# A change to a kernel

A Trainium2 kernel in raw Bass. Each change is traced through the code before it is run; then its result is given, and at the end why.

## The inputs

From the reference program:

~~~python
D_MODEL = 1024
BATCH = 1
SEQ = 512
DEPTH = 1
GRID_W = 64
CTX_LEN = 256
N_Q_HEADS = 8
N_KV_HEADS = 2
HEAD_DIM = 64
GROUP = N_Q_HEADS // N_KV_HEADS
ATTN_DIM = N_Q_HEADS * HEAD_DIM
KV_DIM = N_KV_HEADS * HEAD_DIM
CONV_DIM = D_MODEL - ATTN_DIM
MIX_DIM = ATTN_DIM + CONV_DIM
CONV_K = 3
OFF_K = ATTN_DIM
OFF_V = OFF_K + KV_DIM
OFF_B = OFF_V + KV_DIM
OFF_C = OFF_B + CONV_DIM
OFF_U = OFF_C + CONV_DIM
MIX_IN_DIM = OFF_U + CONV_DIM
D_FF = 2816
N_MOD = 9
ROPE_THETA = 10000.0
Q_BLOCK = 128
ATTN_SCALE = HEAD_DIM ** -0.5
EPS = 1e-6
D_MIX = D_MODEL
RET_HEADS = 4
RET_WIDTH = D_MIX // 2
RET_DK = RET_WIDTH // RET_HEADS
RET_DV = RET_WIDTH // RET_HEADS
GLA_HEADS = 4
GLA_WIDTH = D_MIX - RET_WIDTH
GLA_DV = GLA_WIDTH // GLA_HEADS
GLA_DK = GLA_DV // 2
GLA_RANK = 16
GLA_GATE_NORM = 16.0
CHUNK = 64
ROPE_BASE = 10000.0
N_KEYS = 128
N_EXPERTS = N_KEYS * N_KEYS
PEER_HEADS = 8
PEER_TOPK = 16
PEER_DQ = 256
PEER_BLOCK = 128
N_MOD_2 = 6
IN_COLS = sum(IN_SIZES)
def setup_inputs(seed=0):
    out = dict(first_inputs(seed))
    for name, value in second_inputs(seed + 1).items():
        if name != "x":
            out[name + "_2"] = value
    return out
def setup_inputs(seed=0):
    import zlib
    import numpy as np
    out = dict(_drawn_inputs(seed))
    spreads = {}
    factors = {'norm_ffn1': 4.836,
     'q_norm': 8.0,
     'k_norm': 8.0,
     'attn_out_norm': 3.888,
     'conv_out_norm': 3.896,
     'norm_ffn2': 5.283,
     'norm1_w_2': 5.11,
     'norm2_w_2': 4.561,
     'gla_gk_bias_f_2': 7.121,
     'gla_gk_bias_b_2': 7.716,
     'norm_f_w_2': 2.837}
    for name, (base, spread) in spreads.items():
        noise = np.random.default_rng([zlib.crc32(name.encode()), seed]).standard_normal(out[name].shape)
        drawn = base * np.exp(spread * noise) if base else spread * noise
        out[name] = __import__('jax').numpy.asarray(drawn.astype(out[name].dtype))
    for name, factor in factors.items():
        out[name] = (out[name] * factor).astype(out[name].dtype)
    return out
~~~

## The kernel

This version passes the check below. Parts that the changes do not touch are left out, as marked.

~~~python
from contextlib import ExitStack
import concourse.bass as bass
import numpy as np
from concourse import mybir
F32 = mybir.dt.float32
F32R = mybir.dt.float32r
U32 = mybir.dt.uint32
I32 = mybir.dt.int32
ALU = mybir.AluOpType
ACT = mybir.ActivationFunctionType
AX_X = mybir.AxisListType.X
ds = bass.ds
P = 128
D = 1024
KD = D // P
T = 512
C = 256
TC = T + C
HALF = TC // 2
FF = 2816
FT = FF // P
EPS = 1e-6
W_RING = 4
TILE = KD * P
SLOT = 4096
# ... lines 26 to 34 stand in the diff
CHUNK = 64
NCH = T // CHUNK
GATE_NORM = 16.0
PEER_H, PEER_K, N_KEYS = 8, 16, 128
SLOTS = PEER_H * PEER_K
RING = 8
CREDIT = 2
UNIT = {}
# ... lines 43 to 49 left out
    UNIT[_name] = _at
# ... lines 51 to 64 left out
TILE_FREE = [0] * W_RING + TILE_END[:-W_RING]
# ... lines 66 to 77 left out
N_BIAS = ADA_TILES + MOD_TILES
CONST = {}
# ... lines 80 to 86 stand in the diff
N_DX, N_DC = 896, 640
N_DIST = T + N_DC
# ... lines 89 to 93 left out
def constants():
    t = np.zeros((P, N_CONST), np.float32)
    def put(name, value):
        at, n = CONST[name]
        t[:, at:at + n] = value
    p = np.arange(P)
    put("ident", np.eye(P))
    put("ones", 1.0)
    put("blk64", (p[:, None] // 64 == p[None, :] // 64) / 64)
    pairs, halves = np.zeros((P, P)), np.zeros((P, P))
    pairs[p[0::2] + 1, p[0::2]], pairs[p[0::2], p[0::2] + 1] = -1.0, 1.0
    halves[p[:64] + 64, p[:64]], halves[p[:64], p[:64] + 64] = -1.0, 1.0
    put("swap_pairs", pairs)
    put("swap_halves", halves)
    for kv in range(KV_HEADS):
        put(f"dup{kv}", p[:, None] == kv * 64 + p[None, :] % 64)
    same = p[:, None] // CHUNK == p[None, :] // CHUNK
    put("causal_f", same & (p[:, None] <= p[None, :]))
    put("causal_b", same & (p[:, None] >= p[None, :]))
    reset = np.ones(TC)
# ... lines 114 to 119 stand in the diff
        put(f"mean{n}", 1.0 / n)
    tok, rope = np.arange(T), []
    for name, dim, place in (("pairs", HD, (p % 64) // 2), ("halves", 128, p % 64)):
        n = dim // 4
        inv = (np.float32(10000.0) ** (-np.arange(n, dtype=np.float32) / n)).astype(np.float32)
        ang = np.concatenate([(tok // 64).astype(np.float32)[:, None] * inv,
                              (tok % 64).astype(np.float32)[:, None] * inv], 1).T
# ... lines 127 to 132 stand in the diff
            return ctx.enter_context(nc.sbuf_tensor(name, [parts, cols], dt))
        def sb_split(name, cols):
# ... lines 135 to 138 left out
        def sem(name):
            return ctx.enter_context(nc.semaphore(name))
        acc = pb("acc", [P, 4, 512])
        mod_ps = pb("mod_ps", [P, 512])
        sums = pb("sums", [P, 2, 512])
        misc = pb("misc", [P, 512])
        cst = sb("cst", N_CONST)
# ... lines 146 to 148 left out
        modw = sb("modw", 2 * TILE)
        arena, arena_parts = sb_split("arena", 17148)
        vec = sb("vec", 256)
        cond = sb("cond", 32)
        mods = sb("mods", 2 * N_BIAS)
# ... lines 154 to 157 left out
        tmp = sb("tmp", TC)
        rows1, rows2 = tmp[:, 0:P], tmp[:, P:2 * P]
        logs = tmp
# ... lines 161 to 167 stand in the diff
        def v_(name, j=0, n=1):
            at = ROWS[name][0] + j
            return vec[:, at:at + n]
        ident, ones = c_("ident"), c_("ones")
# ... lines 172 to 176 left out
        hi512r, lo512r = (hid_parts[:, KD * TC * i:KD * TC * i + KD * T].rearrange("p (j t) -> p j t", j=KD) for i in range(2))
# ... lines 178 to 184 stand in the diff
        hgate = halfg[:, :].rearrange("p (n k c) -> p n k c", n=2, k=KD)
        sq = squares[:, :].rearrange("p (s t) -> p s t", s=2)
        def ar(at, *shape):
            n = int(np.prod(shape))
            v = arena[:, at:at + n]
            if len(shape) == 2:
                return v.rearrange("p (a b) -> p a b", a=shape[0])
            if len(shape) == 3:
                return v.rearrange("p (a b c) -> p a b c", a=shape[0], b=shape[1])
            return v
        def hi(at, *shape):
            n = int(np.prod(shape))
            v = hid[:, at:at + n]
            if len(shape) == 2:
                return v.rearrange("p (a b) -> p a b", a=shape[0])
# ... lines 200 to 207 stand in the diff
        sg = squares[:, 0:1024].rearrange("p (s t) -> p s t", s=2)
        qT, kT = ar(0, 4, T), ar(2048, TC)
        kdup, vtok = ar(2816, 2, TC), ar(4352, 6, P)
# ... lines 211 to 221 left out
        DX, DC = hi(3072, 2, N_DX), hi(4864, 2, N_DC)
# ... lines 223 to 246 left out
        stage = [pm(1232 + 16 * i, 16).bitcast(U32) for i in range(2)]
# ... lines 248 to 250 left out
        tok_loaded, tok2_loaded = sem("tok_loaded"), sem("tok2_loaded")
        const_loaded, vec_loaded = sem("const_loaded"), sem("vec_loaded")
        dist_loaded, keys_loaded = sem("dist_loaded"), sem("keys_loaded")
        w_loaded = [sem(f"w_loaded{i}") for i in range(W_RING)]
# ... lines 255 to 264 stand in the diff
        sq_ready, sq_used, rstd_ready = sem("sq_ready"), sem("sq_used"), sem("rstd_ready")
        h_scaled, h_ready, x1_ready = sem("h_scaled"), sem("h_ready"), sem("x1_ready")
        silu_ready = sem("silu_ready")
        dve_step, act_step = sem("dve_step"), sem("act_step")
        normed = sem("normed")
        copied = sem("copied")
        negmax_ready, exp_ready, prob_ready = sem("negmax_ready"), sem("exp_ready"), sem("prob_ready")
        probT_ready, probT_act, probT_dve = sem("probT_ready"), sem("probT_act"), sem("probT_dve")
        o_ready, o_copied = sem("o_ready"), sem("o_copied")
        mods_ready, conv_ready = sem("mods_ready"), sem("conv_ready")
        pairs_loaded, halves_loaded = sem("pairs_loaded"), sem("halves_loaded")
        decay_abs, decay_exp, la_ready, ln_ready = sem("decay_abs"), sem("decay_exp"), sem("la_ready"), sem("ln_ready")
        dist_arg, dist_exp, dist_done = sem("dist_arg"), sem("dist_exp"), sem("dist_done")
        gla_arg, gla_exp, gla_kd, gla_qk = sem("gla_arg"), sem("gla_exp"), sem("gla_kd"), sem("gla_qk")
        gla_states, gla_o = sem("gla_states"), sem("gla_o")
        rowsrc_ready, tile_read, tile_done = sem("rowsrc_ready"), sem("tile_read"), sem("tile_done")
        down_loaded = [sem(f"down_loaded{i}") for i in range(RING)]
        up_loaded = [sem(f"up_loaded{i}") for i in range(RING)]
# ... lines 283 to 292 left out
        def pairs(eng, steps, body, first=0):
            for s in range(first):
                body(s // 2, s % 2)
            if steps // 2 > first // 2:
                with eng.Fori(first // 2, steps // 2) as i:
                    for p in range(2):
                        body(i, p)
            if steps % 2:
                body(steps // 2, 0)
        def emptied(eng, u):
            eng.wait_ge(acc_free[u % 2], u // 2 + CREDIT)
        @block.tensor
        def _(pe):
            n = Tally()
            for p in range(2):
                pe.sem_inc(acc_free[p], 1)
# ... lines 309 to 311 left out
            def product(o, w, x, k, last):
                return nc.tensor.matmul(o, w, x, start=(k == 0), stop=(k == last))
            def stat(tiles, t, weights):
                for j in range(tiles):
# ... lines 316 to 321 left out
                    else:
                        for hf in range(2):
                            mm = product(sums[:, hf, 0:HALF], weights, sq[:, s, hf * HALF:(hf + 1) * HALF], j, tiles - 1)
# ... lines 325 to 336 stand in the diff
                nc.tensor.matmul(o, wh, low, start=False, stop=False)
                return nc.tensor.matmul(o, wl, high, start=False, stop=last)
# ... lines 339 to 349 left out
            nc.tensor.transpose(misc[:, 0:N_ROWS], rows1[0:N_ROWS, :], ident[0:N_ROWS, 0:N_ROWS])
            nc.tensor.transpose(misc[:, 128:128 + N_BIAS], rows2[0:N_BIAS, :],
# ... lines 352 to 368 stand in the diff
                        b = 2 * (u0 % 2)
                        pe.wait_ge(acc_free[u0 % 2], i * halves + (u0 // 2 + 1))
                        for m in range(2):
                            s = s0 + 2 * sub + m
                            if hf == 0:
                                pe.wait_ge(w_ready, i * 4 + (s + 1))
                            for k in range(KD):
                                if isinstance(i, int) and q == 0 and m == 0:
                                    pe.wait_ge(h_ready, h_before + k + 1)
# ... lines 378 to 394 stand in the diff
                    for hf in range(halves):
                        u0 = base + p * halves + hf
                        b = 2 * (u0 % 2)
                        pe.wait_ge(acc_free[u0 % 2], i * halves + (u0 // 2 + 1))
                        for f in range(FT):
# ... lines 400 to 411 stand in the diff
                for hf in range(halves):
                    for i, k in enumerate(order):
                        if arriving and hf == 0:
# ... lines 415 to 492 left out
            stat(4, T, c_("mean512"))
            for t in range(KD):
# ... lines 495 to 501 stand in the diff
                to_features(UNIT["tokens2"] + r, tok2[:, r, :])
            stat(KD, T, c_("mean1024"))
            stat(KD, TC, c_("mean1024"))
# ... lines 505 to 564 left out
            for d in range(2):
                base = UNIT[f"gla{d}"]
# ... lines 567 to 593 left out
                def gla_out(h):
                    emptied(pe, base + 5 + h)
                    for r in range(4):
                        nc.tensor.matmul(banks[h][:, r * P:(r + 1) * P], gv[:, r, h * P:(h + 1) * P],
                                         gP[:, h % 2, r * P:(r + 1) * P], start=(d == 0 and r == 0), stop=False,
                                         skip_group_check=True)
# ... lines 600 to 666 left out
                    nc.tensor.matmul(acc[:, b + hf, :], c_("zero"), cst[:, 0:512], start=True, stop=False, skip_group_check=True)
# ... lines 668 to 677 left out
                    mm = nc.tensor.matmul(acc[:, b + hf, :], c_("zero"), cst[:, 0:512], start=False, stop=True, skip_group_check=True)
                mm.then_inc(tile_done, 1)
        @block.scalar
        def _(act):
# ... lines 682 to 693 left out
            def halves(o):
# ... lines 695 to 709 left out
            def shift(norm, high, low, tile, t, stage):
                act.wait_ge(mods_ready, stage)
# ... lines 712 to 721 left out
            def ahead(s):
                s += W_RING
                if s < N_TILES:
# ... lines 725 to 762 stand in the diff
            for name in ("q_norm", "k_norm"):
                for hf in range(2):
                    at = ROWS[name][0]
                    act.dma_start(rows1[at:at + 1, hf * 64:(hf + 1) * 64], a[name]).then_inc(vec_loaded, 16)
            act.dma_start(rows2[0:ADA_TILES, :], flat(a["b_ada"]).rearrange("(r q) -> r q", q=P)).then_inc(vec_loaded, 16)
            act.dma_start(rows2[ADA_TILES:N_BIAS, :], flat(a["b_mod_2"]).rearrange("(r q) -> r q", q=P)).then_inc(vec_loaded, 16)
            act.dma_start(dec[:, 0:4], a["ret_decay_f_2"].to_broadcast([P, 4])).then_inc(vec_loaded, 16)
            act.dma_start(dec[:, 4:8], a["ret_decay_b_2"].to_broadcast([P, 4])).then_inc(vec_loaded, 16)
# ... lines 771 to 776 stand in the diff
                run(x_[:, :, r * P:(r + 1) * P], wide(b).rearrange("p (j t) -> p j t", j=KD), ACT.Copy).then_inc(acc_free[u % 2], 1)
            act.wait_ge(vec_ready, 1)
            for blk, pair in enumerate((("c", "c_ctx"), ("c_2", "c_ctx_2"))):
                for w, name in enumerate(pair):
                    run(cnd[:, blk, :, w], v_(name, 0, KD), ACT.Silu).then_inc(cond_ready, 1)
# ... lines 782 to 785 left out
            run(dec[:, 16:24], dec[:, 8:16], ACT.Exp, scale=-1.0).then_inc(decay_exp, 1)
# ... lines 787 to 796 stand in the diff
            shift(1, hi768r, lo768, 3 * KD, TC, 2)
            def take(name, t, o, func=ACT.Copy, cols=T):
# ... lines 799 to 831 left out
            for step in range(32 + 4):
# ... lines 833 to 847 left out
                if step >= 7 and (step - 7) % 4 == 0 or step == 35:
# ... lines 849 to 851 left out
                    run(mixT[rows, h // 2, :], misc[rows, :], ACT.Copy).then_inc(o_copied, 1)
# ... lines 853 to 862 left out
            def behind(name):
                s = TILE_OF[name]
                for j in range(KD - W_RING):
                    ahead(s + j)
# ... lines 867 to 873 stand in the diff
                emptied(act, UNIT["tokens2"])
                emptied(act, UNIT["tokens2"] + 1)
# ... lines 876 to 939 left out
            for d in range(2):
                base = UNIT[f"gla{d}"]
# ... lines 942 to 1012 left out
            for t in range(4):
                first = t * PEER_H
# ... lines 1015 to 1021 left out
        def _(dve):
# ... lines 1023 to 1031 left out
            def free(ins, u):
                ins.then_inc(acc_free[u % 2], 1)
            def wide(b, cols=1024):
                return acc[:, b:b + 2, :].rearrange("p a n -> p (a n)")[:, 0:cols]
            def halves(o):
# ... lines 1037 to 1040 left out
            def scale(norm, high, low, part, t, tile):
                kinds = ((0, 0, T), (1, T, TC))[:1 if t == T else 2]
                for j in range(KD + 1):
                    if j < KD:
                        for c, lo, up_to in kinds:
                            ins = V.scalar_tensor_tensor(low[:, j, lo:up_to], x_[:, j, lo:up_to], gain[:, norm, j, c:c + 1], rstd[:, lo:up_to],
                                                         ALU.mult, ALU.mult)
                        ins.then_inc(h_scaled, 1)
                    if j >= 1:
                        dve.wait_ge(h_high, 8 * norm + j)
                        for c, lo, up_to in kinds:
                            ins = V.scalar_tensor_tensor(part[:, j - 1, lo:up_to], low[:, j - 1, lo:up_to],
                                                         mod[:, tile + j - 1, c:c + 1], high[:, j - 1, lo:up_to], ALU.add, ALU.subtract)
                        ins.then_inc(h_ready, 1)
            def low_of(part, y, high, j, count):
# ... lines 1056 to 1065 stand in the diff
                for norm, name, tile in gain_of:
                    ins = V.scalar_tensor_tensor(gain[:, norm], mod[:, tile:tile + KD, :], 1.0,
                                                 v_(name, 0, KD).unsqueeze(2).to_broadcast([P, KD, 2]), ALU.add, ALU.mult)
                for ffn, tile in half_of:
# ... lines 1070 to 1108 stand in the diff
                        u0 = base + p * sides + hf
                        dve.wait_ge(acc_ready, i * 2 * sides + (u0 + 1))
                        at, b = 0, 2 * (u0 % 2)
                        parts = [(0, 0, T)] if sides == 1 else [(0, 0, HALF)] if hf == 0 else [(0, HALF, T), (1, T, TC)]
                        for kind, lo, hi_ in parts:
                            x1 = resid[:, ds(i * 2 * TC + (p * TC + lo), hi_ - lo)]
                            ins = V.scalar_tensor_tensor(x1, acc[:, b, at:at + hi_ - lo],
                                                         halfg[:, ds(i * 4 + (16 * ffn + 2 * p + kind), 1)], x1,
# ... lines 1117 to 1124 stand in the diff
                b = unit(u)
                free(V.tensor_copy(x_[:, :, r * P:(r + 1) * P], wide(b).rearrange("p (j t) -> p j t", j=KD)), u)
            dve.wait_ge(vec_turned, 1)
            V.tensor_copy(vec[:, 0:N_ROWS], misc[:, 0:N_ROWS])
            V.tensor_copy(vec[:, 128:128 + N_BIAS], misc[:, 128:128 + N_BIAS]).then_inc(vec_ready, 1)
# ... lines 1130 to 1135 stand in the diff
            dve.wait_ge(decay_exp, 1)
            z, s_, s2, series, least = (dec[:, 16 + 8 * i:24 + 8 * i] for i in range(5))
            link(V.tensor_scalar(s2, z, 2.0, None, ALU.add))
# ... lines 1139 to 1142 left out
            for odd in range(17, 1, -2):
                link(V.scalar_tensor_tensor(series, series, 1.0 / odd, s2, ALU.add, ALU.mult))
            link(V.scalar_tensor_tensor(series, series, 1.0, s_, ALU.add, ALU.mult))
            link(V.tensor_scalar(least, dec[:, 0:8], 0.0, None, ALU.min))
# ... lines 1147 to 1156 stand in the diff
            b = unit(u)
            free(V.tensor_copy(halves(sq[:, 0, :]), acc[:, b:b + 2, 0:HALF]), u)
# ... lines 1159 to 1165 left out
            for t in range(5):
                width, dst = (T, qT[:, t, :]) if t < 4 else (TC, kT)
# ... lines 1168 to 1193 left out
            for step in range(32 + 3):
# ... lines 1195 to 1206 left out
                if step >= 3:
# ... lines 1208 to 1211 left out
                    V.tensor_copy(probT[:, (u // 4) % 2, 3:6, (u % 4) * P:(u % 4 + 1) * P],
                                  sums[:, 1, 0:HALF].rearrange("p (r n) -> p r n", r=3)).then_inc(probT_dve, 1)
# ... lines 1214 to 1218 left out
            def gated_residual(name, gate_tile):
                for j in range(KD):
                    u = UNIT[name] + j
                    b = unit(u)
                    free(V.scalar_tensor_tensor(x_[:, j, 0:T], acc[:, b, :], mod[:, gate_tile + j, 0:1], x_[:, j, 0:T],
                                                ALU.mult, ALU.add), u)
# ... lines 1225 to 1231 stand in the diff
            for r in range(2):
# ... lines 1233 to 1261 left out
            def distances(h):
                x1 = DX[:, h % 2, :]
# ... lines 1264 to 1293 left out
            for d in range(2):
                base = UNIT[f"gla{d}"]
# ... lines 1296 to 1300 left out
                else:
                    link(ins)
                    for pr in range(2):
                        G4 = chunks(gG[:, pr, 0:T])
                        ins = V.tensor_tensor(chunks(gE[:, pr, 0:T]), G4[:, :, CHUNK - 1:CHUNK].to_broadcast([P, NCH, CHUNK]), G4, ALU.subtract)
                    link(ins)
                    for pr in range(2):
                        ins = V.tensor_tensor(gE[:, pr, 0:T], gE[:, pr, 0:T], la[:, d, pr, 0:T], ALU.add)
# ... lines 1309 to 1313 left out
                    V.scalar_tensor_tensor(gqz[:, h, :], gq[:, h // 2, :], c_("head_rows")[:, h % 2:h % 2 + 1], e[:, h // 2, 0:T],
                                           ALU.mult, ALU.mult).then_inc(gla_qk, 1)
# ... lines 1316 to 1319 left out
                for pr in range(2):
                    if d == 0:
                        G4 = chunks(gG[:, pr, 0:T])
                        V.tensor_tensor(chunks(gE[:, pr, 0:T]), G4[:, :, CHUNK - 1:CHUNK].to_broadcast([P, NCH, CHUNK]), G4, ALU.subtract)
                        ins = V.tensor_tensor(gE[:, pr, T:TC], gG[:, pr, TC - 1:TC].to_broadcast([P, C]), gG[:, pr, T:TC], ALU.subtract)
                    else:
                        ins = V.tensor_tensor(gE[:, pr, :], gG[:, pr, :], la[:, d, pr, :], ALU.subtract)
# ... lines 1327 to 1336 left out
                for pr in range(2):
                    u = base + 3 + pr
                    b = unit(u)
                    for i in range(NCH - 1):
                        c = order[i]
                        ins = V.scalar_tensor_tensor(gS[:, pr, order[i + 1], :], gS[:, pr, c, :], gla_decay[:, pr, c:c + 1],
# ... lines 1343 to 1379 left out
            def topk(i):
                done = [0]
                def step(ins):
                    done[0] += 1
                    ins.then_inc(topk_step, 1)
                    dve.wait_ge(topk_step, i * TOPK_STEPS + done[0])
                    dve.sem_inc(dve_go, 1)
# ... lines 1387 to 1415 left out
                for m in range(2):
                    half = pick[:, 16 * m:16 * m + 16, :]
                    ins = V.tensor_tensor(half, half, key_no[:, 16 * m:16 * m + 16].unsqueeze(1).to_broadcast([P, 16, 16]), ALU.mult)
# ... lines 1419 to 1434 left out
            def weights(i):
# ... lines 1436 to 1507 left out
        def _(sp):
            sp.sem_inc(tile_read, CREDIT)
            def features(w):
                return w.rearrange("(k p) n -> p k n", p=P)
            def tile_load(s, w, col, cols=P, free=None):
                if free is None:
                    free = TILE_FREE[s]
# ... lines 1515 to 1521 left out
            def ffn_in(name, w, halves):
                s0 = TILE_OF[name]
                def step(i):
                    for f in range(2):
                        for m in range(2):
                            s = s0 + 2 * f + m
                            free = TILE_FREE[s] if isinstance(i, int) else i * 2 * halves + (UNIT[name] + (f - 1) * halves)
                            tile_load(s, w, i * 256 + (f * P + m * FF), free=free)
                step(0)
                with sp.Fori(1, FT // 2) as i:
                    step(i)
            def ffn_out(name, w, units):
                def step(i, p):
                    it = i * 2 + p
                    if isinstance(i, int):
                        sp.wait_ge(acc_ready, UNIT[name])
                    else:
                        sp.wait_ge(acc_ready, it * units + (UNIT[name] - units))
                    for m in range(2):
                        f = slice(11 * m, 11 * m + 11)
                        sp.dma_start(Wf[:, p, f, :], w.rearrange("(f p) n -> p f n", p=P)[:, f, ds(it * P, P)]).then_inc(f_loaded[p], 16)
                pairs(sp, 8, step, first=2)
            for r in range(4):
                sp.dma_start(tok[:, r, :], a["x"][0][r * P:(r + 1) * P, :]).then_inc(tok_loaded, 16)
            for r in range(2):
                sp.dma_start(tok[:, 4 + r, :], a["ctx"][0][r * P:(r + 1) * P, :]).then_inc(tok_loaded, 16)
            for name in ("c", "c_ctx", "norm_ffn1", "norm_mix", "attn_out_norm", "conv_out_norm", "norm_ffn2",
                         "final_norm", "c_2", "c_ctx_2", "norm1_w_2", "norm2_w_2", "norm_f_w_2",
# ... lines 1550 to 1559 stand in the diff
            sp.wait_ge(acc_ready, UNIT["rope_q"])
            sp.dma_start(hid[:, 0:2 * T], a["rope"][:, 0:2 * T]).then_inc(pairs_loaded, 16)
            stage_load("mix_out", a["w_mix_out"][0])
            sp.wait_ge(acc_ready, UNIT["ffn2_in"])
            for r in range(2):
                sp.dma_start(tok2[:, r, :], a["ctx_2"][0][r * P:(r + 1) * P, :]).then_inc(tok2_loaded, 16)
# ... lines 1566 to 1568 left out
            sp.wait_ge(acc_ready, UNIT["rope_r"])
            sp.dma_start(hid[:, 1152:1152 + 2 * T], a["rope"][:, 2 * T:4 * T]).then_inc(halves_loaded, 16)
            sp.dma_start(dist, a["dist"]).then_inc(dist_loaded, 16)
            stage_load("w_out", a["w_out_2"][0])
            sp.wait_ge(acc_ready, UNIT["w_out"] + 1)
# ... lines 1574 to 1577 left out
            for t in range(4):
                sp.wait_ge(fin_ready, t + 1)
                sp.dma_start(out[0][t * P:(t + 1) * P, :], fin).then_inc(out_stored, 16)
            sp.wait_ge(out_stored, 4 * 16)
def kernel(**inputs):
    import concourse.bacc as bacc
# ... lines 1584 to 1590 stand in the diff
    out = nc.dram_tensor("out", (1, T, D), F32, kind="ExternalOutput").ap()
# ... lines 1592 to 1594 left out
~~~

## The check

Each version is built for the chip and then run in the instruction-level simulator with its race detector on. The run must end, and the outputs must be finite and agree with the reference within bounds. A version can fail by a data race, a semaphore race, a deadlock, NaN or inf, wrong values, a read of memory that it has not written, or a refusal by the build. The simulator fills memory that was never written with NaN and refuses most reads of bytes that still belong to an earlier tile.

## Change 1, to the kernel above

~~~diff
--- before.py
+++ after.py
@@ -26,9 +26,13 @@
 FIRST_MODS = 2 * KD
 ADA_TILES = 9 * KD
 MOD_TILES = 6 * KD
-ADA_LATER, MOD_PER_SLOT = ADA_TILES - FIRST_MODS, (5, 4)
-MOD_LOOPS = ((0, 2, 2), (2, 5, 1))
-N_LATER = ADA_LATER + MOD_TILES
+MOD_COLS = 4 * P
+ADA_GROUPS, MOD_GROUPS = ADA_TILES * P // MOD_COLS, MOD_TILES * P // MOD_COLS
+N_GROUPS = ADA_GROUPS + MOD_GROUPS
+FIRST_GROUPS = FIRST_MODS * P // MOD_COLS
+FIRST_HALVES = 2 * FIRST_GROUPS
+ADA_STEPS = (ADA_GROUPS - FIRST_GROUPS) // 2
+OUT_HALVES = FIRST_HALVES + 2 * FT
 HEADS, KV_HEADS, HD = 8, 2, 64
 RET_SCALE = 128 ** -0.5
 GLA_SCALE = 64 ** -0.5
@@ -80,7 +84,7 @@
 _at = 0
 for _name, _n in (("ident", P), ("ones", P), ("blk64", P), ("swap_pairs", P), ("swap_halves", P),
                   ("dup0", P), ("dup1", P), ("causal_f", P), ("causal_b", P), ("chunk_reset", TC),
-                  ("head_rows", 2), ("iota16", 16), ("eps", 1), ("zero", P), ("mean1024", P), ("mean512", P), ("mean128", P)):
+                  ("head_rows", 2), ("sel", 2), ("iota16", 16), ("eps", 1), ("zero", P), ("mean1024", P), ("mean512", P), ("mean128", P)):
     CONST[_name] = (_at, _n)
     _at += _n
 N_CONST = _at
@@ -114,6 +118,7 @@
     reset[0:T:CHUNK], reset[T] = 0.0, 0.0
     put("chunk_reset", reset[None, :])
     put("head_rows", np.stack([p < 64, p >= 64], 1) * GLA_SCALE)
+    put("sel", np.stack([p % 32 == 0, p % 32 == 1], 1))
     put("iota16", np.arange(16)[None, :])
     put("eps", EPS)
     for n in (1024, 512, 128):
@@ -127,6 +132,12 @@
         rope += [np.cos(ang)[place], np.sin(ang)[place]]
     dist = np.arange(N_DIST)[None, :] - 384 - p[:, None]
     return {"const": t, "dist": dist.astype(np.float32), "rope": np.concatenate(rope, 1).astype(np.float32)}
+def grouped(inputs):
+    out = {}
+    for name in ("w_ada", "w_mod_2"):
+        w = np.asarray(inputs[name])
+        out[name] = w.reshape(KD, P, -1, MOD_COLS).transpose(2, 1, 0, 3).reshape(-1, P, KD * MOD_COLS)
+    return out
 def build(nc, a, out):
     with ExitStack() as ctx:
         def sb(name, cols, dt=F32, parts=P):
@@ -161,7 +172,7 @@
         dec = sb("dec", 80)
         gkup = sb("gkup", 2 * 256, parts=32)
         small = sb("small", 24)
-        partials = sb("partials", 2 * 2 * P)
+        modrows = sb("modrows", MOD_COLS)
         def c_(name, parts=P):
             at, n = CONST[name]
             return cst[0:parts, at:at + n]
@@ -178,7 +189,7 @@
         Wlor, Whir = (wring_parts[:, SLOT * i:SLOT * (i + 1)].rearrange("p (s k n) -> p s k n", s=W_RING, k=KD) for i in range(2))
         mix_hir, mixTr, y_hir, yTr = (arena_parts[:, at:at + KD * T].rearrange("p (j t) -> p j t", j=KD) for at in (0, 11272, 4096, 0))
         Wf = wring[:, :].rearrange("p (s n) -> p s n", s=2)[:, :, 0:FT * P].rearrange("p s (f n) -> p s f n", f=FT)
-        Mw = modw[:, 0:2048].rearrange("p (s k n) -> p s k n", s=2, k=KD)
+        Mw = modw[:, 0:2048].rearrange("p (k n) -> p k n", k=4)
         cnd = cond[:, :].rearrange("p (b k c) -> p b k c", b=2, k=KD)
         mod = mods[:, :].rearrange("p (t c) -> p t c", c=2)
         gain = gains[:, :].rearrange("p (n k c) -> p n k c", n=5, k=KD)
@@ -200,8 +211,7 @@
             if len(shape) == 3:
                 return v.rearrange("p (a b c) -> p a b c", a=shape[0], b=shape[1])
             return v
-        Mfirst = [hi(2048 * i, KD, 256) for i in range(6)] + [ar(6144 + 2048 * i, KD, 256) for i in range(2)]
-        partial = partials[:, :].rearrange("p (s c n) -> p s c n", s=2, c=2)
+        Mfirst = [hi(2048 * i, 4, MOD_COLS) for i in range(6)] + [ar(6144 + 2048 * i, 4, MOD_COLS) for i in range(2)]
         tok = ar(0, 6, D)
         tok2 = ar(11264, 2, D)
         ff768, ff512 = ar(0, FT, TC), ar(0, FT, T)
@@ -255,10 +265,10 @@
         w_high, w_ready = sem("w_high"), sem("w_ready")
         f_loaded = [sem(f"f_loaded{i}") for i in range(2)]
         h_high, y_high, y_ready = sem("h_high"), sem("y_high"), sem("y_ready")
-        mod_loaded = [sem(f"mod_loaded{i}") for i in range(2)]
-        first_loaded = [sem(f"first_loaded{i}") for i in range(8)]
-        first_used, mod_step, pool_go = sem("first_used"), sem("mod_step"), sem("pool_go")
-        partial_ready, partial_used = sem("partial_ready"), sem("partial_used")
+        mod_loaded = sem("mod_loaded")
+        first_loaded = [sem(f"first_loaded{i}") for i in range(FIRST_HALVES)]
+        pool_go = sem("pool_go")
+        mod_half_done, modrows_ready, mod_turned = sem("mod_half_done"), sem("modrows_ready"), sem("mod_turned")
         acc_ready = sem("acc_ready")
         acc_free = [sem(f"acc_free{i}") for i in range(2)]
         rows_zeroed, vec_turned, vec_ready, cond_ready = sem("rows_zeroed"), sem("vec_turned"), sem("vec_ready"), sem("cond_ready")
@@ -325,12 +335,24 @@
                     mm.then_inc(sq_used, 1)
                     n.sq += 1
                 n.job += 1
-            def mod_sum(p, m, column, conds=2):
-                pe.wait_ge(partial_ready, m + 1)
-                n_cols = 2 // conds
-                for c in range(conds):
-                    mm = nc.tensor.matmul(mod_ps[:, ds(column + c, n_cols)], partial[:, p, c, :], ones[:, 0:n_cols], start=True, stop=True)
-                mm.then_inc(partial_used, 1)
+            def mod_half(o, weights, blk, half):
+                for j in range(4):
+                    mm = nc.tensor.matmul(o[32 * j:32 * j + 2, :], cnd[:, blk, 4 * half + j, :], weights[:, j, :],
+                                          start=(half == 0), stop=(half == 1), skip_group_check=True)
+                mm.then_inc(mod_half_done, 1)
+            def mod_turn(group):
+                pe.wait_ge(modrows_ready, group + 1)
+                for t in range(4):
+                    mm = nc.tensor.matmul(mod_ps[:, ds(group * 8 + 2 * t, 2)], modrows[:, t * P:(t + 1) * P], c_("sel"), start=True, stop=True)
+                mm.then_inc(mod_turned, 1)
+            def mod_later(half, group, blk, landed, first=False):
+                if half == 0:
+                    if first:
+                        pe.wait_ge(modrows_ready, group)
+                    else:
+                        mod_turn(group - 1)
+                pe.wait_ge(mod_loaded, landed)
+                mod_half(misc, Mw, blk, half)
             def split_product(o, s, k, cols, high, low, first, last):
                 wh, wl = Whir[:, s, k, 0:cols], Wlor[:, s, k, 0:cols]
                 nc.tensor.matmul(o, wh, high, start=first, stop=False)
@@ -352,17 +374,22 @@
                                 ident[0:N_BIAS, 0:N_BIAS]).then_inc(vec_turned, 1)
             stat(KD, TC, c_("mean1024"))
             pe.wait_ge(cond_ready, 4)
-            for i in range(8):
-                pe.wait_ge(first_loaded[i], 16)
-                for t in range(2):
-                    for k in range(KD):
-                        mm = product(mod_ps[:, 4 * i + 2 * t:4 * i + 2 * t + 2], Mfirst[i][:, k, t * P:(t + 1) * P], cnd[:, 0, k, :], k, KD - 1)
-                mm.then_inc(first_used, 1)
-            def ffn_in(name, width, halves, first, per, count, h_before):
+            emptied(pe, UNIT["tokens"] + 4)
+            emptied(pe, UNIT["tokens"] + 5)
+            for bank in (misc[:, :], *(acc[:, g, :] for g in range(FIRST_GROUPS))):
+                nc.tensor.matmul(bank, c_("zero"), cst[:, 0:512], start=True, stop=True)
+            for group in range(FIRST_GROUPS):
+                for half in range(2):
+                    pe.wait_ge(first_loaded[2 * group + half], 16)
+                    mod_half(acc[:, group, :], Mfirst[2 * group + half], 0, half)
+                if group:
+                    mod_turn(group - 1)
+            mod_turn(FIRST_GROUPS - 1)
+            def ffn_in(name, width, halves, h_before, mods=False):
                 units = 2 * halves
                 high, low = (hi768r, lo768r) if halves == 2 else (hi512r, lo512r)
                 base, s0 = UNIT[name], TILE_OF[name]
-                def step(i, odd, conds):
+                def step(i, blk):
                     for q in range(units):
                         sub, hf = q // halves, q % halves
                         u0 = base + q
@@ -378,17 +405,17 @@
                                 at = slice(hf * width, (hf + 1) * width)
                                 mm = split_product(acc[:, b + m, 0:width], s % W_RING, k, P, high[:, k, at], low[:, k, at], k == 0, k == KD - 1)
                         mm.then_inc(acc_ready, 1)
-                        for tile in range(q * per // units, (q + 1) * per // units):
-                            m = i * per + (first + tile)
-                            mod_sum((first + tile + odd * per) % 2, m, m * 2 + 2 * FIRST_MODS, conds)
-                step(0, 0, 2)
-                for start, stop, conds in MOD_LOOPS:
-                    with pe.Fori(start, stop) as j:
-                        for odd in (1, 2):
-                            step(j * 2 + odd, odd, conds)
-                for m in range(first + 11 * per, first + count):
-                    mod_sum(m % 2, m, m * 2 + 2 * FIRST_MODS, 1)
-            def ffn_out(name, width, halves, ff, uses):
+                        if mods:
+                            mod_later(q % 2, i * 2 + (FIRST_GROUPS + q // 2), blk, i * 64 + 16 * (q + 1), isinstance(i, int) and q == 0)
+                step(0, 0)
+                if mods:
+                    for start, stop, blk in ((1, ADA_STEPS, 0), (ADA_STEPS, FT // 2, 1)):
+                        with pe.Fori(start, stop) as i:
+                            step(i, blk)
+                else:
+                    with pe.Fori(1, FT // 2) as i:
+                        step(i, 0)
+            def ffn_out(name, width, halves, ff, uses, mods=False):
                 base = UNIT[name]
                 def step(i, p):
                     pe.wait_ge(f_loaded[p], i * 32 + (uses * 128 + 32))
@@ -400,12 +427,15 @@
                             mm = product(acc[:, b, 0:width], Wf[:, p, f, :],
                                          ff[:, f, hf * width:(hf + 1) * width], f, FT - 1)
                         mm.then_inc(acc_ready, 1)
+                    if mods:
+                        mod_later(p, i + OUT_HALVES // 2, 1, i * 32 + 16 * (2 * FT + p + 1))
                 emptied(pe, base - 1)
                 emptied(pe, base - 2)
                 pairs(pe, 8, step)
-            ffn_in("ffn1_in", HALF, 2, 0, MOD_PER_SLOT[0], ADA_LATER, 0)
-            ffn_out("ffn1_out", HALF, 2, ff768, 0)
+            ffn_in("ffn1_in", HALF, 2, 0, mods=True)
+            ffn_out("ffn1_out", HALF, 2, ff768, 0, mods=True)
             stat(KD, TC, c_("mean1024"))
+            mod_turn(N_GROUPS - 1)
             def feature_tile(u, s, high, low, width=T, halves=1, cols=P, arriving=None, order=range(KD)):
                 b = begin(u)
                 pe.wait_ge(w_ready, s + 1)
@@ -495,7 +525,7 @@
                 feature_tile(UNIT["mix_out"] + t, TILE_OF["mix_out"] + t, mix_hir, mixTr,
                              arriving=(y_ready, 0) if t == 0 else None, order=(4, 5, 6, 7, 0, 1, 2, 3))
             stat(KD, T, c_("mean1024"))
-            ffn_in("ffn2_in", T, 1, ADA_LATER, MOD_PER_SLOT[1], MOD_TILES, 16)
+            ffn_in("ffn2_in", T, 1, 16)
             ffn_out("ffn2_out", T, 1, ff512, 1)
             pe.wait_ge(tok2_loaded, 32)
             for r in range(2):
@@ -725,38 +755,41 @@
                     high_part(s)
             def high_of(dst, src, j):
                 run(dst[:, j, :], src[:, j, :], ACT.Copy).then_inc(y_high, 1)
-            def mod_load(p, m, ahead_in):
-                w, number0 = ahead_in
-                act.wait_ge(partial_ready, m + 1)
-                act.dma_start(Mw[:, p, :, :], w.rearrange("(k p) n -> p k n", p=P)[:, :, ds(m * P + (2 - number0) * P, P)]
-                              ).then_inc(mod_loaded[p], 16)
-            def silus(name, width, halves, first, per, count):
+            def mod_load(w, group, half, done):
+                if done is not None:
+                    act.wait_ge(mod_half_done, done)
+                act.dma_start(Mw, w.rearrange("g p (h k n) -> g p h k n", h=2, k=4)[ds(group, 1), :, half, :, :].rearrange("g p k n -> (g p) k n")
+                              ).then_inc(mod_loaded, 16)
+            def silus(name, width, halves, mods=False):
                 base, s0, units = UNIT[name], TILE_OF[name], 2 * halves
-                def source(m):
-                    return (a["w_ada"][0], -FIRST_MODS) if m + 2 < ADA_LATER else (a["w_mod_2"][0], ADA_LATER)
-                def step(i, odd):
+                def step(i, w=None):
                     for q in range(units):
-                        for tile in range(q * per // units, (q + 1) * per // units):
-                            m = i * per + (first + tile)
-                            if not isinstance(m, int):
-                                mod_load((first + tile + odd * per) % 2, m, source(first))
-                            elif m + 2 < N_LATER:
-                                mod_load(m % 2, m, source(m))
                         u0 = base + q
                         act.wait_ge(acc_ready, i * units + (u0 + 1))
                         run(sg[:, u0 % 2, 0:width], acc[:, 2 * (u0 % 2), 0:width], ACT.Silu).then_inc(silu_ready, 1)
                         if q % halves == halves - 1 and not (isinstance(i, int) and i == FT // 2 - 1):
                             for m in range(2):
                                 high_part(s0 + W_RING + 2 * (q // halves) + m, i)
-                step(0, 0)
-                with act.Fori(0, 4) as j:
-                    for odd in (1, 2):
-                        step(j * 2 + odd, odd)
-                for i in (9, 10):
-                    step(i, i)
-                for m in range(first + 11 * per, first + count):
-                    if m + 2 < N_LATER:
-                        mod_load(m % 2, m, source(m))
+                        if mods:
+                            group, source = i * 2 + (FIRST_GROUPS + (q + 1) // 2), w
+                            if isinstance(i, int):
+                                source = a["w_ada"] if group < ADA_GROUPS else a["w_mod_2"]
+                            if source is a["w_mod_2"]:
+                                group = group - ADA_GROUPS
+                            mod_load(source, group, (q + 1) % 2, i * units + (FIRST_HALVES + q + 1))
+                if not mods:
+                    step(0)
+                    with act.Fori(1, FT // 2 - 1) as i:
+                        step(i)
+                    step(FT // 2 - 1)
+                    return
+                step(0)
+                with act.Fori(1, ADA_STEPS - 1) as i:
+                    step(i, a["w_ada"])
+                step(ADA_STEPS - 1)
+                with act.Fori(ADA_STEPS, FT // 2 - 1) as i:
+                    step(i, a["w_mod_2"])
+                step(FT // 2 - 1)
             act.dma_start(cst[:, :], a["const"]).then_inc(const_loaded, 16)
             at, rows = ROWS["conv_w"]
             act.dma_start(rows1[at:at + rows, :], a["conv_w"].rearrange("l k (j q) -> (l k j) q", q=P)).then_inc(vec_loaded, 16)
@@ -771,6 +804,7 @@
             act.wait_ge(rows_zeroed, 1)
             act.dma_start(gkup[0:16, 0:256], a["gla_gk_up_f_2"][0]).then_inc(vec_loaded, 16)
             act.dma_start(gkup[16:32, 256:512], a["gla_gk_up_b_2"][0]).then_inc(vec_loaded, 16)
+            mod_load(a["w_ada"], FIRST_GROUPS, 0, None)
             for r in range(1, 6, 2):
                 u = UNIT["tokens"] + r
                 b = unit(u)
@@ -787,10 +821,13 @@
             for s in range(W_RING):
                 high_part(s)
             shift(0, hi768r, lo768, 0, TC, 1)
-            silus("ffn1_in", HALF, 2, 0, MOD_PER_SLOT[0], ADA_LATER)
+            silus("ffn1_in", HALF, 2, mods=True)
             def updated(name, j, units):
                 for q in range(units):
                     emptied(act, UNIT[name] + units * j + q)
+                if name == "ffn1_out" and j < KD - 1:
+                    half = OUT_HALVES + j + 1
+                    mod_load(a["w_mod_2"], half // 2 - ADA_GROUPS, half % 2, half)
                 return x_[:, j, :] if units == 2 else x_[:, j, 0:T]
             s0 = TILE_OF["mix_in"]
             stat(KD, TC, lambda j: updated("ffn1_out", j, 2), meanwhile=range(s0, s0 + W_RING))
@@ -867,7 +904,7 @@
                 stat(KD, T, lambda j: updated(name, j, 1), meanwhile=range(s + KD, s + KD + W_RING))
             behind("mix_out")
             shift(2, hi512r, lo512, 6 * KD, T, 2)
-            silus("ffn2_in", T, 1, ADA_LATER, MOD_PER_SLOT[1], MOD_TILES)
+            silus("ffn2_in", T, 1)
             stat(KD, T, lambda j: updated("ffn2_out", j, 1))
             def renormed(j):
                 act.wait_ge(x1_ready, j + 1)
@@ -1056,10 +1093,7 @@
                 dve.wait_ge(y_high, count)
                 V.tensor_tensor(part[:, j, :], y[:, j, :], high[:, j, :], ALU.subtract).then_inc(y_ready, 1)
             def modulation(stage, first, last, gain_of, half_of):
-                if stage == 1:
-                    dve.wait_ge(first_used, 8)
-                else:
-                    dve.wait_ge(partial_used, CREDIT + last - FIRST_MODS)
+                dve.wait_ge(mod_turned, last // 4)
                 link(V.tensor_tensor(mod[:, first:last, :],
                                      mod_ps[:, 2 * first:2 * last].rearrange("p (t c) -> p t c", c=2),
                                      vec[:, 128 + first:128 + last].unsqueeze(2).to_broadcast([P, last - first, 2]), ALU.add))
@@ -1070,39 +1104,24 @@
                     ins = V.tensor_scalar(hgate[:, ffn], mod[:, tile:tile + KD, :], 0.5, None, ALU.mult)
                 ins.then_inc(mods_ready, 1)
                 dve.wait_ge(mods_ready, stage)
-            def mod_products(p, m, uses, blk, conds=2):
-                dve.wait_ge(partial_used, m + 1)
-                dve.wait_ge(mod_loaded[p], uses * 16)
-                for k in range(KD):
-                    if k:
-                        dve.wait_ge(mod_step, m * (KD - 1) + k)
-                    for c in range(conds):
-                        sum_, w, x1 = partial[:, p, c, :], Mw[:, p, k, :], cnd[:, blk, k, c:c + 1]
-                        if k == 0:
-                            ins = V.tensor_scalar(sum_, w, x1, None, ALU.mult)
-                        else:
-                            ins = V.scalar_tensor_tensor(sum_, w, x1, sum_, ALU.mult, ALU.add)
-                    ins.then_inc(mod_step if k < KD - 1 else partial_ready, 1)
-            def swiglu(name, width, sides, done, blk, first, per, count):
+            def mod_rows(source, group):
+                dve.wait_ge(mod_half_done, group * 2 + 2)
+                V.tensor_copy(modrows[:, :], source).then_inc(modrows_ready, 1)
+            def swiglu(name, width, sides, done, mods=False):
                 units, base = 2 * sides, UNIT[name]
-                def step(j, odd, conds):
+                def step(i):
                     for q in range(units):
-                        u0 = base + odd * units + q
+                        u0 = base + q
                         sub, hf = q // sides, q % sides
-                        for tile in range(q * per // units, (q + 1) * per // units):
-                            n0 = odd * per + first + tile
-                            mod_products(n0 % 2, j * (2 * per) + n0, j * per + (n0 // 2 + 1), blk, conds)
-                        dve.wait_ge(silu_ready, j * 2 * units + (done + odd * units + q + 1))
-                        free(V.tensor_tensor(arena[:, ds(j * 4 * width * sides + ((2 * odd + sub) * sides + hf) * width, width)],
+                        dve.wait_ge(silu_ready, i * units + (done + q + 1))
+                        free(V.tensor_tensor(arena[:, ds(i * 2 * width * sides + (sub * sides + hf) * width, width)],
                                              sg[:, u0 % 2, 0:width], acc[:, 2 * (u0 % 2) + 1, 0:width], ALU.mult), u0)
-                step(0, 0, 2)
-                for start, stop, conds in MOD_LOOPS:
-                    with dve.Fori(start, stop) as j:
-                        for odd in (1, 2):
-                            step(j, odd, conds)
-                for m in range(first + 11 * per, first + count):
-                    mod_products(m % 2, m, m // 2 + 1, blk, 1)
-            def residual(name, sides, ffn):
+                        if mods and q % 2 == 1:
+                            mod_rows(misc[:, :], i * 2 + (FIRST_GROUPS + q // 2))
+                step(0)
+                with dve.Fori(1, FT // 2) as i:
+                    step(i)
+            def residual(name, sides, ffn, mods=False):
                 base = UNIT[name]
                 def step(i, p):
                     for hf in range(sides):
@@ -1117,8 +1136,9 @@
                                                          ALU.mult, ALU.add)
                             at += hi_ - lo
                         free(ins, u0)
+                    if mods and p == 1:
+                        mod_rows(misc[:, :], i + OUT_HALVES // 2)
                 pairs(dve, KD, step)
-            dve.sem_inc(partial_used, CREDIT)
             V.memset(gkup[:, :], 0.0).then_inc(rows_zeroed, 1)
             for r in range(0, 6, 2):
                 u = UNIT["tokens"] + r
@@ -1130,6 +1150,10 @@
             dve.wait_ge(vec_ready, 1)
             dve.wait_ge(vec_loaded, 16 * N_VEC_DMAS)
             V.scalar_tensor_tensor(dec[:, 8:16], dec[:, 0:8], -1.0, dec[:, 0:8], ALU.mult, ALU.max).then_inc(decay_abs, 1)
+            for group in range(FIRST_GROUPS):
+                if group:
+                    dve.wait_ge(mod_turned, group)
+                mod_rows(acc[:, group, :], group)
             stat()
             modulation(1, 0, FIRST_MODS, [(0, "norm_ffn1", KD)], [])
             scale(0, hi768r, lo768, lo768r, TC, 0)
@@ -1147,10 +1171,10 @@
             link(V.scalar_tensor_tensor(dec[:, 8:16], series, -2.0, least, ALU.mult, ALU.add))
             V.tensor_scalar(dec[:, 16:20], dec[:, 12:16], -1.0, None, ALU.mult)
             link(V.tensor_scalar(dec[:, 20:24], dec[:, 12:16], 640.0 + P, None, ALU.mult))
-            swiglu("ffn1_in", HALF, 2, 0, 0, 0, MOD_PER_SLOT[0], ADA_LATER)
+            swiglu("ffn1_in", HALF, 2, 0, mods=True)
             modulation(2, FIRST_MODS, ADA_TILES, [(1, "norm_mix", 4 * KD), (2, "norm_ffn2", 7 * KD)],
                        [(0, 2 * KD), (1, 8 * KD)])
-            residual("ffn1_out", 2, 0)
+            residual("ffn1_out", 2, 0, mods=True)
             stat()
             scale(1, hi768r, lo768, lo768r, TC, 3 * KD)
             u = UNIT["v"]
@@ -1225,7 +1249,7 @@
             gated_residual("mix_out", 5 * KD)
             stat()
             scale(2, hi512r, lo512, lo512r, T, 6 * KD)
-            swiglu("ffn2_in", T, 1, 44, 1, ADA_LATER, MOD_PER_SLOT[1], MOD_TILES)
+            swiglu("ffn2_in", T, 1, 44)
             blk2 = ADA_TILES
             modulation(3, blk2, N_BIAS, [(3, "norm1_w_2", blk2 + KD), (4, "norm2_w_2", blk2 + 4 * KD)], [])
             residual("ffn2_out", 1, 1)
@@ -1550,10 +1574,9 @@
                          "gla_gk_bias_f_2", "gla_gk_bias_b_2"):
                 at, rows = ROWS[name]
                 sp.dma_start(rows1[at:at + rows, :], flat(a[name]).rearrange("(r q) -> r q", q=P)).then_inc(vec_loaded, 16)
-            for i in range(8):
-                sp.dma_start(Mfirst[i], features(a["w_ada"][0])[:, :, i * 256:(i + 1) * 256]).then_inc(first_loaded[i], 16)
-            for m in range(2):
-                sp.dma_start(Mw[:, m, :, :], features(a["w_ada"][0])[:, :, ds((FIRST_MODS + m) * P, P)]).then_inc(mod_loaded[m], 16)
+            for half in range(FIRST_HALVES):
+                sp.dma_start(Mfirst[half], a["w_ada"][half // 2].rearrange("p (h k n) -> p h k n", h=2, k=4)[:, half % 2, :, :]
+                             ).then_inc(first_loaded[half], 16)
             ffn_in("ffn1_in", a["w_ffn1_in"][0], 2)
             ffn_out("ffn1_out", a["w_ffn1_out"][0], 2)
             stage_load("mix_in", a["w_mix_in"][0])
@@ -1584,7 +1607,7 @@
     from concourse.bass_utils import run_bass_kernel_spmd
     nc = bacc.Bacc("TRN2", target_bir_lowering=False, num_devices=1)
     arrays, aps = {}, {}
-    for name, value in {**inputs, **constants()}.items():
+    for name, value in {**inputs, **constants(), **grouped(inputs)}.items():
         value = np.ascontiguousarray(value)
         arrays[f"in_{name}"] = value
         aps[name] = nc.dram_tensor(f"in_{name}", value.shape, mybir.dt.from_np(value.dtype), kind="ExternalInput").ap()
~~~

### Trace

1. The hunks, in order.
   - Constants: ADA_GROUPS = 72·128/512 = 18, MOD_GROUPS = 12, N_GROUPS = 30, FIRST_GROUPS = 4, FIRST_HALVES = 8, ADA_STEPS = 7, OUT_HALVES = 8+44 = 52.
   - CONST gains `sel` (2 columns). `grouped` re-lays `w_ada` and `w_mod_2` on the host.
   - SBUF: `partials` (512 columns) becomes `modrows` (512). `Mw` becomes one [P,4,512] buffer, and `Mfirst` has new inner shapes.
   - Semaphores: one `mod_loaded`, plus `mod_half_done`, `modrows_ready` and `mod_turned`.
   - PE: `mod_half`, `mod_turn`, `mod_later`; zeroing of `misc` and the acc banks; calls in `ffn_in` and `ffn_out`.
   - ACT: `mod_load` in `silus` and in `updated`.
   - DVE: `mod_rows` at the start, in `swiglu` and in `residual`; new wait in `modulation`.
   - SP: first loads from the grouped arrays. Host: `grouped(inputs)` added.

2. Layout. With one leading layer, w_ada holds 1024·9216 values, so the reshape gives (8,128,18,512), then (18,128,8,512), then (18,128,4096). `a["w_ada"][half // 2]` split h=2,k=4 gives k-tile 4·half+j, which matches `cnd[:, blk, 4 * half + j, :]`. w_mod_2 gives 12 groups in the same way. `Mfirst` keeps 2048 columns per piece: hid 0..12287 and arena 6144..10239, beside `tok` at 0..6143. Closed.

3. Arithmetic. `mod_half` writes rows 32j and 32j+1 of one bank, j = 0..3, with start on half 0. The Trainium skill's PSUM page makes the zero region bank × 32-partition quadrant, so the four starts do not clear one another. Output starts 0/32/64/96 are its column tile positions. `mod_turn` multiplies by `sel` (p%32 equal to 0 or 1), summing the four rows into each of two columns. The other rows must be finite: the `c_("zero")` matmuls write all 128 partitions of `misc` and acc banks 0..3 first. The product is right.

4. First four groups. Could a token unit still be unread in acc? `emptied(pe, UNIT["tokens"] + 4)` and `+ 5` cover both parities. `misc` was read by DVE before `vec_ready`, which precedes `cond_ready` 4. DVE copies group g after `mod_half_done` 2g+2, and for g>0 after `mod_turned` g, so `modrows` is not overwritten while read. PE runs `mod_turn(g-1)` after the halves of g. `mod_turn(3)` waits for `modrows_ready` 4, so acc is free before ffn1_in. `modulation(1)` waits for 16//4 = 4 turns. Closed.

5. ffn1_in counts. ACT loads half 8 early, for `mod_loaded` 16.
   - i=0: PE q=0 waits for 16, q=1 for 32, q=3 for 64. ACT at q=0 waits for `mod_half_done` 9, then loads group 4 half 1; at q=3 it waits for 12 and loads group 6 half 0.
   - i=6: q=0 loads group 16 half 1, q=3 reaches group 18, taken as w_mod_2 group 0.
   - i=7: PE uses blk 1 for groups 18 and 19, matching the source.
   - i=10: q=3 waits for 52 and loads group 26 half 0, index 8.
   
   Only one load is outstanding, so the shared semaphore is not met early.

6. ffn1_in cycle? PE at q=2 runs `mod_turn(4)`, needing `modrows_ready` 5, from DVE after unit q=1 and `mod_half_done` 10. That half needs the load ACT issued at q=0. PE half q=0 needs nothing later from ACT. No cycle. DVE's rewrite of `modrows` follows the previous turn, because that turn precedes the halves on PE and matmuls complete in order.

7. `modulation(2, ...)` waits for `mod_turned` 18, then DVE reads `mod_ps[:, 32:144]`. Can PE write that bank then? In ffn1_out step 0, PE runs `mod_turn(25)`, writing columns 200..207 after `modrows_ready` 26. DVE raised that 26 in its last `swiglu` trip, before `modulation(2)`. No printed wait orders the read against this write. The bytes are disjoint but the bank is the same, and the PSUM page says to guard by bank × quadrant. In time, 44 products of 384 columns stand between them, so an actual overlap is unlikely. An open hazard, possible rather than certain.

8. ffn1_out counts. PE step j = 2i+p waits for `i * 32 + 16 * (2 * FT + p + 1)`: j=0 needs 45 loads, j=1 needs 46, j=4 needs 49, j=7 needs 52. `silus` and the early load give exactly 45. The rest come one at a time from `updated("ffn1_out", j, 2)`: j=0 issues load 46, j=6 issues load 52. Totals match.

9. When does ACT call `updated`? It is the source function of `stat(KD, TC, lambda j: updated("ffn1_out", j, 2), ...)`, so each call belongs to squaring feature tile j. The squares go to `sq = squares[:, :].rearrange("p (s t) -> p s t", s=2)`, which has two slots. PE releases a slot with `mm.then_inc(sq_used, 1)` inside its own `stat`. On PE that `stat(KD, TC, c_("mean1024"))` comes after `ffn_out("ffn1_out", HALF, 2, ff768, 0, mods=True)` has ended.

10. Run it by hand. ACT squares tile 0 (load 46) and tile 1 (load 47) into slots 0 and 1. Tile 2 may at most call `updated` first (load 48), but its square needs slot 0, which is released only by PE's `stat`. PE runs steps 0..3 with loads 45..48. At step 4 it executes `pe.wait_ge(mod_loaded, ...)` for 49·16 = 784. Load 49 is issued in `updated(j=3)`, which ACT reaches only after the square of tile 2. If the slot wait precedes the source call, PE stops one step earlier.

11. Is there a way out? The body of ACT's `stat` is left out, but two slots and a `sq_used` handshake are printed. Writing square 2 without waiting would destroy an unread square. Before the change PE's ffn1_out waited on no work from ACT's squaring loop, so ACT could stall there harmlessly. Now ACT waits for `sq_used` from PE, and PE waits for `mod_loaded` from ACT. DVE also stalls, at `mod_rows` or `acc_ready`, and cannot release either. The cycle closes on every schedule.

12. Remaining places. `modulation(3)` waits for 30 turns, the last being `mod_turn(N_GROUPS - 1)`, which also protects `misc` from later users. ffn2_in without `mods` keeps trips 0, 1..9 and 10 on ACT, and DVE's address `i * 2 * width * sides` equals the old one. The SBUF change is 2 columns.

13. Weighing. The bank overlap of step 7 comes earlier in the program but depends on timing or on how strict the detector is. The ring of steps 9 to 11 follows from two slots against eight tiles and stops PE about half-way through ffn1_out. The forecast is a hang. The remaining doubt lies in the unseen body of ACT's `stat`.

Verdict before the run: it deadlocks (chance of passing: 8 in 100).

### Result

The version failed with a data race.

~~~text
PsumBankConflict: PSUM bank conflict (core 0): PE WRITE(mod_ps) and the earlier DVE READ(mod_ps) both use PSUM bank 4, partitions 0-31, and nothing orders them: the earlier instruction is DVE instruction #130 and engine PE is only synchronized with DVE instructions through #129.
Prior Instruction I-7981 : DVE TensorTensor wait:S[mod_turned]>=18 out=[dt.float32@mods_set+32:[[240, 128], [1, 112]]] in=[dt.float32@mod_ps_set+32:[[512, 128], [1, 112]], dt.float32@vec_set+144:[[256, 128], [1, 56], [0, 2]]] op=AluOpType.add  update:S[dve_step]++1
Current Instruction I-1141 :  PE Matmult out=[dt.float32@mod_ps_set:R[PE_tmp_1139][[512, 128], [1, 2]]] in=[dt.float32@cst_set+1922:[[2453, 128], [1, 2]], dt.float32@modrows_set:[[512, 128], [1, 128]]] start_tensor_calc=True stop_tensor_calc=True tile_size=(128, 128) tile_position=(0, 0) 
~~~

## Trying a fix

Step 7 found it: DVE #130, after mod_turned>=18, reads mod_ps; PE, synchronized through #129, runs mod_turn(25) unordered. PE must wait for mods_ready 2. Steps 9 to 11 likely show a hidden ring: later w_mod_2 loads must leave ACT's updated.

~~~diff
--- before.py
+++ after.py
@@ -432,4 +432,6 @@
                 emptied(pe, base - 1)
                 emptied(pe, base - 2)
+                if mods:
+                    pe.wait_ge(mods_ready, 2)
                 pairs(pe, 8, step)
             ffn_in("ffn1_in", HALF, 2, 0, mods=True)
@@ -826,8 +828,7 @@
                 for q in range(units):
                     emptied(act, UNIT[name] + units * j + q)
-                if name == "ffn1_out" and j < KD - 1:
-                    half = OUT_HALVES + j + 1
-                    mod_load(a["w_mod_2"], half // 2 - ADA_GROUPS, half % 2, half)
                 return x_[:, j, :] if units == 2 else x_[:, j, 0:T]
+            for half in range(OUT_HALVES + 1, 2 * N_GROUPS):
+                mod_load(a["w_mod_2"], half // 2 - ADA_GROUPS, half % 2, half)
             s0 = TILE_OF["mix_in"]
             stat(KD, TC, lambda j: updated("ffn1_out", j, 2), meanwhile=range(s0, s0 + W_RING))
~~~

mods_ready reaches 2 only after the linked mod_ps read, and DVE needs nothing from ffn1_out before it, so the wait orders turn 25 without a cycle. The seven loads keep their counts, 53 to 59, and now precede the squares, so PE can finish all eight steps. Squaring starts later, but no printed PE wait in ffn1_out needs it. The risk left is in ACT's unseen stat or in numerical bounds never reached before. Chance of passing: 85 in 100.

The patched version passed the check.

The run confirms that the two hunks together pass; the patched version was not run on a chip. The `mods_ready` wait cures the race. It gives up the overlap of the first `ffn1_out` products with `modulation(2)`. The moved loads answer a ring guessed from ACT's left-out `stat`; no run tested that hunk alone. They put ACT's first squares behind half 58 of PE's work.

## Why change 1 failed

The deciding rule is the Trainium skill's PSUM page: guard by bank × quadrant, not by address. Before the change the same read was covered. `modulation(2)` waited for all 56 later ada sums. The next write to `mod_ps` came in `ffn2_in`, after a `partial_ready` that DVE raised behind the read.

On a chip, an overlap would raise `PSUM_COLLISION`. The 44 products ahead of the write make one unlikely, and none was run.

The trace in hindsight. Step 7 found the right pair, then left it as "An open hazard, possible rather than certain". It let 44 products of distance weigh against the race. The race detector asks for a chain of waits, and step 7 itself had found no printed wait that orders the pair. Step 13 then ranked by timing, although `mod_turn(25)` runs in `ffn1_out` step 0, while the suspected hang stops PE only at step 3 or 4. The race had to be met first.

The second fault, steps 9 to 11, was not shown by any run. The printed handshake makes it likely, but "The cycle closes on every schedule" was put too firmly while ACT's `stat` is left out. The patched version does not have that ring, because it issues the seven `mod_load` calls for halves 53 to 59 before ACT's `stat`, where they wait only on `mod_half_done`.

To carry over. When one engine starts to use a PSUM bank and quadrant that another engine may still be using, look for a wait, direct or through a chain of waits, on an increment attached to that earlier use or to a later compute instruction or drain of the same engine; disjoint columns and a long stretch of matmuls between do not order the pair. Rank such a gap by where the program first reaches it, not by how likely the overlap is.
